# A change to a kernel

A Trainium2 kernel in raw Bass. Each change is traced through the code before it is run; then its result is given, and at the end why.

## The inputs

From the reference program:

~~~python
D_MODEL = 1024
BATCH = 1
SEQ = 512
DEPTH = 1
N_MIXERS = 4
QBLOCK = 128
NORM_EPS = 1e-6
NEG_BIG = -1e30
F32 = jnp.float32
DA_HEADS = 8
DA_HEAD_DIM = 64
DA_IN_WIDTH = 3 * DA_HEADS * 2 * DA_HEAD_DIM
NSA_HEADS = 16
NSA_KV_GROUPS = 2
NSA_HEAD_DIM = 64
NSA_QBLOCK = 64
CMP_BLOCK = 32
CMP_STRIDE = 16
CMP_HIDDEN = 256
SEL_BLOCK = 64
N_SELECT = 8
WINDOW = 512
NSA_IN_WIDTH = NSA_HEADS * NSA_HEAD_DIM + 6 * NSA_KV_GROUPS * NSA_HEAD_DIM + 3 * NSA_HEADS
GDN_HEADS = 8
GDN_HEAD_DIM = 128
GDN_CHUNK = 64
GDN_IN_WIDTH = 4 * GDN_HEADS * GDN_HEAD_DIM + 2 * GDN_HEADS
CONV_WIDTH = 4
LRU_WIDTH = D_MODEL
LRU_BLOCKS = 4
LRU_C = 8.0
N_GROUPS = 4
EXPERTS_PER_GROUP = 4
N_EXPERTS = N_GROUPS * EXPERTS_PER_GROUP
TOP_K_IN_GROUP = 2
D_EXPERT = 512
CTX_LEN = 256
GRID_W = 64
F_WIDTH = D_MODEL // 2
F_GROUPS = 4
F_GROUP_DIM = F_WIDTH // F_GROUPS
HEAD_DIM = 64
NA_WIDTH = D_MODEL - F_WIDTH
NA_HEADS = NA_WIDTH // HEAD_DIM
MIX_WIDTH = F_WIDTH + NA_WIDTH
WIN_ROWS_MAX = 8
def setup_inputs(seed=0):
    out = dict(first_inputs(seed))
    for name, value in second_inputs(seed + 1).items():
        if name != "x":
            out[name + "_2"] = value
    return out
def setup_inputs(seed=0):
    import zlib
    import numpy as np
    out = dict(_drawn_inputs(seed))
    spreads = {}
    factors = {'norm_ffn': 2.993,
     'da_q_norm': 4.668,
     'da_k_norm': 3.983,
     'da_lambda_q1': 2.874,
     'da_lambda_k2': 7.724,
     'da_subln': 3.412,
     'moe_b_group': 4.564,
     'moe_b_router': 8.0,
     'ctx_2': 2.855,
     'norm_g_2': 7.559,
     'b_ada_2': 3.702,
     'q_norm_g_2': 8.0,
     'k_norm_g_2': 8.0,
     'rel_bias_2': 40.174}
    for name, (base, spread) in spreads.items():
        noise = np.random.default_rng([zlib.crc32(name.encode()), seed]).standard_normal(out[name].shape)
        drawn = base * np.exp(spread * noise) if base else spread * noise
        out[name] = jnp.asarray(drawn.astype(out[name].dtype))
    for name, factor in factors.items():
        out[name] = (out[name] * factor).astype(out[name].dtype)
    return out
~~~

## The kernel

This version passes the check below. Parts that the changes do not touch are left out, as marked.

~~~python
from contextlib import ExitStack
import numpy as np
import concourse.bass as bass
from concourse import mybir
ALU = mybir.AluOpType
ACT = mybir.ActivationFunctionType
AX = mybir.AxisListType
F32 = mybir.dt.float32
I32 = mybir.dt.int32
U32 = mybir.dt.uint32
P = 128
SEQ, D = 512, 1024
TT = SEQ // P
KD = D // P
LAST = SEQ - P
EPS = 1e-6
HEADS, DH = 8, 64
CH = 512
QK_CHUNKS = 4
LAMBDA_INIT = 0.2
BIG = 1e30
GROUPS, PER_GROUP = 4, 4
EXPERTS = GROUPS * PER_GROUP
F = 512
FC = F // P
CAP, SUB = 96, 32
PASSES = 3
QUADS = EXPERTS // 4
SETS = QUADS * PASSES
SPILL = 10
ROWS = (SETS + SPILL) * P
TO_SUB = 1.5 * SUB * 2.0 ** 23
CTX = 256
CT = CTX // P
GRID = 64
ROWS_G = SEQ // GRID
H2 = 8
W2 = 512
QC, KC = 16, 32
KEY_COL = [0, 8, 24, 32]
SHIFT = [16, 8, 8, 0]
MASK = [0, 1, 1, 2]
REL_W = 63
FREQ = SEQ // 2 + 1
PARTS = {"f_in": 0, "f_gate": 1, "q": 2, "k": 3, "v": 4, "na_gate": 5}
SLOTS = 6
W_IN, W_OUT, W_MOE = 0, (6, 9), 10
ADA_CHUNKS = 6
ADA_ROWS_BEHIND = {("q1", 4): 0, ("k0", 1): 1, ("k0", 6): 2, ("k1", 4): 3, ("k1", 6): 4, ("unit", 16): 5}
ADA_SLOT = [4, 5, 1, 1, 2, 1]
UNITS_FIRST = 18
V_STEPS = 16
def unit(j):
    if j < QK_CHUNKS * TT:
        return divmod(j, TT)
    t, c = divmod(j - QK_CHUNKS * TT, 2)
    return QK_CHUNKS + c, t
def kernel_program(nc, A, out):
    with ExitStack() as ctx:
        build(nc, ctx, A, out)
def attention_steps(s):
    todo = []
    pair, second = divmod(s, 2)
    if s == 14:
        todo.append(("oT0", 0))
    if s < V_STEPS:
        todo.append(("v", 3 * pair + second))
    if s == 14:
        todo.append(("oT1", 0))
    if s < TT * HEADS:
        todo.append(("scores", s))
    if s == 10:
        todo.append(("o_first", 0))
    if 1 <= s <= TT * HEADS:
        todo.append(("pd", s - 1))
    if 2 <= s < TT * HEADS + 2:
        todo.append(("pdT", s - 2))
# ... lines 78 to 99 left out
ATTENTION_STEPS = HEADS * TT + 16
# ... lines 101 to 119 left out
def x_set_in(m, s):
    return s + 1 if m == 0 and s < PASSES - 1 else None
SUB_SETS = 4 * SETS
def moe_tile(s, j):
    q, p = divmod(s, PASSES)
    return q, (4 * p + j) // PASSES
FIRST_LOADS = [(0, 0), (1, 0), (0, 1), (0, 2), (0, 3), (1, 1)]
def moe_load(q, m, r):
    return W_MOE + (FIRST_LOADS.index((m, r)) if (q, m, r) < (1, 0, 0) and (m, r) in FIRST_LOADS else 12 * q + 4 * m + r)
# ... lines 129 to 131 left out
SEVEN = ("q1", "k0", "k1"), ("v", "q", "u", "ng", "fg")
HALF = SEQ // 2
PRODUCTS = [("A11", "B11"), ("A12", "B21"), ("S2", "T2"), ("S1", "T1"), ("S3", "T3"), ("S4", "B22"), ("A22", "T4")]
SUMS_BEHIND = [None, 5, 1, 4, 3, 6, 7]
SUM_OF = {1: ("c11", 3, "c22"), 2: ("c22", 4, "c12"), 3: ("c22", 5, "c21"), 4: ("c21", 4, "c22"),
          5: ("c11", 2, "c11"), 6: ("c12", 6, "c12"), 7: ("c21", 7, "c21")}
Q_BLOCKS = [(1, 1), (0, 0), (0, 1), (1, 0)]
QK_T_BEHIND = {("q1", 2): [3], ("q1", 7): [4], ("k0", 1): [5], ("k0", 2): [6], ("k0", 3): [7], ("k0", 7): [8],
               ("k1", 1): [9], ("k1", 2): [10], ("k1", 3): [11], ("k1", 7): [12], ("unit", 16): [13, 14],
               ("unit", 17): [15]}
HEADS_T_BEHIND = {("v", 2): 5, ("q", 7): 6, ("u", 1): 7, ("u", 2): 8, ("u", 3): 9}
PAIRS = TT * H2 // 2
def last_rows_in(what, t, k):
    return 2 * t + k // 4 if what == "ck" and k % 4 == 3 else None
def x3_tile_in(what, t):
    return t + 1 if what == "k" and t < TT - 1 else None
MIXER_STEPS = PAIRS // 2 + 1
OUT_LAST = [(0, 2), (2, 4), (4, 8)]
BEFORE_PT = [[], [("fourier", 2)], [("fourier", 4)], [("fourier", 5)],
             [("out_f", 0)], [("out_f", 1)], [("out_f", 2)], [("out_last", 0)], []]
AMID_PT = [[("fourier", 1)], [("fourier", 3)], [("fourier_rest", 4)], [("fourier_rest", 5)],
           [("out_f_rest", 0)], [("out_f_rest", 1)], [("out_f_rest", 2)], [("out_last", 1)], []]
EVEN, ODD = FREQ // 2 + 1, FREQ // 2
# ... lines 155 to 179 left out
def build(nc, ctx, A, out):
    def sb(name, shape, dt=F32):
        return ctx.enter_context(nc.sbuf_tensor(name, shape, dt))
    def sem(name):
        return ctx.enter_context(nc.semaphore(name))
# ... lines 185 to 189 left out
    ring = sb("ring", [P, SLOTS, 4096])
# ... lines 191 to 195 left out
    tri = sb("tri", [P, P])
    ones = sb("ones", [P, P])
    g_x = sb("g_x", [P, D])
    dist = g_x[:, 0:512]
# ... lines 200 to 315 left out
    xn_d = nc.dram_tensor("xn_d", (SEQ, D), F32).ap()
    xq_d = nc.dram_tensor("xq_d", (SEQ, D), F32).ap()
    xn_quarters = xq_d.rearrange("t (q c) -> (t q) c", q=4)
    ids_d = nc.dram_tensor("ids_d", (ROWS, 1), I32).ap()
    y_d = nc.dram_tensor("y_d", (ROWS, D), F32).ap()
    v_d = nc.dram_tensor("v_d", (SEQ, W2), F32).ap()
    psum = ctx.enter_context(nc.psum_tensor("psum", [P, 8, 512], F32))
    SC = [psum[:, 0:2, :], psum[:, 2:4, :]]
    TP = [psum[:, 4, :], psum[:, 5, :]]
    MM = [psum[:, 6, :], psum[:, 7, :]]
# ... lines 326 to 330 left out
    def book(c, *key):
        turn[(c, *key)] = count[c]
        count[c] += 1
# ... lines 334 to 337 left out
    def book_behind(*place):
        for j in QK_T_BEHIND.get(place, []):
            book("tp", "qkT", j)
        if place in ADA_ROWS_BEHIND:
            book("tp", "ada_rows", ADA_ROWS_BEHIND[place])
# ... lines 343 to 390 left out
    for t in range(TT):
        book("sc", "last", t)
    for i, item in enumerate(PROJ2):
        if item == ("ck", 1):
            book("tp", "x3T", 0)
# ... lines 396 to 431 left out
    def buf(c, n):
        return bufs[c][n % 2]
    x_half = {"A11": x3T[:, 0:4, 0:HALF], "A12": x3T[:, 4:8, 0:HALF], "A21": x3T[:, 0:4, HALF:SEQ],
              "A22": x3T[:, 4:8, HALF:SEQ], **{f"S{n + 1}": s_sum[:, n] for n in range(4)}}
    source = {"ck": "k", "k": "k", "v": "v", "q": "q", "u": "f_in", "ng": "na_gate", "fg": "f_gate"}
    def w_half(what):
        i = SEVEN[0].index(what) + 1 if what in SEVEN[0] else slot_of[source[what]][0]
        w = ring[:, i, :].rearrange("p (k n) -> p k n", k=KD)
        lo, hi = w[:, 0:4, :], w[:, 4:8, :]
        return {"B11": lo[:, :, 0:256], "B12": lo[:, :, 256:512], "B21": hi[:, :, 0:256], "B22": hi[:, :, 256:512],
                "T1": t_sum[what][:, 0], "T2": t_sum[what][:, 1], "T3": lo[:, :, 256:512], "T4": lo[:, :, 0:256]}
    def bank(f, j, step):
        n = 7 * j + step - 1
        b = sc_before % 2 if f else 0
        return [SC[b][:, 0, :], SC[1 - b][:, 0, :], SC[1 - b][:, 1, :], MM[0], MM[1], SC[b][:, 1, :]][n % 6]
    def claim(eng, c, n, more=0):
        if n >= 2:
            eng.wait_ge(free[c][n % 2], more + n // 2)
    def filled(eng, c, n, more=0):
        eng.wait_ge(full[c][n % 2], more + (n // 2 + 1))
    def drained(eng, c, n, more=0):
        eng.wait_ge(free[c][n % 2], more + (n // 2 + 1))
    def fill(ins, c, n):
        ins.then_inc(full[c][n % 2], 1)
    def drain(ins, c, n):
        ins.then_inc(free[c][n % 2], 1)
    x_loaded = [sem(f"x_loaded{t}") for t in range(TT)]
    gain_loaded = sem("gain_loaded")
    first_landed = sem("first_landed")
    early_loaded, late_loaded = sem("early_loaded"), sem("late_loaded")
    w_landed = [sem(f"w_landed{i}") for i in range(SLOTS)]
    pool_consts = sem("pool_consts")
    dve_done, act_done, pool_done = sem("dve_done"), sem("act_done"), sem("pool_done")
    ssq_ready = sem("ssq_ready")
    ms_ready = sem("ms_ready")
    rstd_ready = sem("rstd_ready")
    gains_scaled = sem("gains_scaled")
    sq_ready = sem("sq_ready")
    qk_ms_ready = sem("qk_ms_ready")
    qk_rstd_ready = sem("qk_rstd_ready")
    lam_sum, lam_exp = sem("lam_sum"), sem("lam_exp")
    q_scale_ready = sem("q_scale_ready")
    exp_ready = sem("exp_ready")
    pd_ready = sem("pd_ready")
    o_sq_ready = sem("o_sq_ready")
    o_ms_ready, o_rstd_ready = sem("o_ms_ready"), sem("o_rstd_ready")
    o_norm_ready = sem("o_norm_ready")
    xs2_ready = sem("xs2_ready")
    w_rt_ready = sem("w_rt_ready")
    ge_in, ge_out = sem("ge_in"), sem("ge_out")
    sel_ready = sem("sel_ready")
    rows_ready = sem("rows_ready")
    y_zeroed = sem("y_zeroed")
# ... lines 485 to 522 left out
    mix_ready = sem("mix_ready")
    out_ready = sem("out_ready")
    product_done = [sem(f"product_done{f}") for f in range(2)]
    s_ready, t_ready = ([sem(f"{name}{f}") for f in range(2)] for name in ("s_ready", "t_ready"))
    p1_copied = [sem(f"p1_copied{f}") for f in range(2)]
    sum_done = [sem(f"sum_done{f}") for f in range(2)]
    qk_scaled = sem("qk_scaled")
    diag_ready, rstd_row_ready, h_scaled = sem("diag_ready"), sem("rstd_row_ready"), sem("h_scaled")
    q_scaled = sem("q_scaled")
    gate_done = sem("gate_done")
    u_ready = sem("u_ready")
    def spill_count(eng):
        eng.wait_ge(spill_ready, 1)
        return eng.value_load(spill_i[0:1, SPILL:SPILL + 1], min_val=0, max_val=SPILL)
    block = ctx.enter_context(nc.Block())
    @block.sync
    def _(sp):
        def load(i, src, k=KD):
            dst = ring[:, i % SLOTS, :].rearrange("p (k n) -> p k n", k=k)
            sp.dma_start(dst, src).then_inc(w_landed[i % SLOTS], 16)
        w_in = A["da_w_in"][0].rearrange("(k p) n -> p k n", p=P)
        for t in range(TT):
            sp.dma_start(x[:, t, :], A["x"][0, t * P:(t + 1) * P, :]).then_inc(x_loaded[t], 16)
            if t == 0:
                for b in range(2):
                    ks = slice(4 * b, 4 * b + 4)
                    sp.dma_start(ring[:, W_IN, :].rearrange("p (k n) -> p k n", k=KD)[:, ks, :],
                                 w_in[:, ks, 0:CH]).then_inc(first_landed if b == 0 else w_landed[W_IN], 16)
        w_ada = A["w_ada_2"][0].rearrange("(k p) n -> p k n", p=P)
        def load_ada(c):
            sp.dma_start(ring[:, ADA_SLOT[c], :].rearrange("p (k n) -> p k n", k=KD),
                         w_ada[:, :, c * 512:(c + 1) * 512]).then_inc(ada_landed[c], 16)
        for c in range(1, 4):
            load(W_IN + c, w_in[:, :, c * CH:(c + 1) * CH])
        load_ada(0)
        load_ada(1)
        with nc.allow_non_contiguous_dma(reason="small vectors laid along partitions"):
            sp.dma_start(cond[:, :, 0], A["c_2"][0].rearrange("(k p) -> p k", p=P)).then_inc(second_loaded, 16)
            sp.dma_start(cond[:, :, 1], A["c_ctx_2"].rearrange("(k p) -> p k", p=P)).then_inc(second_loaded, 16)
            sp.dma_start(b_ada[:], A["b_ada_2"][0].rearrange("(k p) -> p k", p=P)).then_inc(second_loaded, 16)
            sp.dma_start(norm_g[:], A["norm_g_2"][0].rearrange("(k p) -> p k", p=P)).then_inc(second_loaded, 16)
            for n, name in enumerate(("q_norm_g_2", "k_norm_g_2")):
                for c in range(2):
                    sp.dma_start(qk_gain2[c * DH:(c + 1) * DH, n:n + 1],
                                 A[name].rearrange("a d -> d a")).then_inc(second_loaded, 16)
            sp.dma_start(mask[:], A["mask"]).then_inc(second_loaded, 16)
            sp.dma_start(chan[:], A["chan"]).then_inc(second_loaded, 16)
        w_out = A["da_w_out"][0].rearrange("(k p) n -> p k n", p=P)
        with nc.allow_non_contiguous_dma(reason="small vectors laid along partitions"):
            sp.dma_start(gain2[:], A["norm_ffn"][0].rearrange("(p k) -> p k", p=P)).then_inc(late_loaded, 16)
            sp.dma_start(sub_gain[:], A["da_subln"].rearrange("a d -> d a")).then_inc(late_loaded, 16)
            for n, name in enumerate(("da_lambda_q1", "da_lambda_q2", "da_lambda_k1", "da_lambda_k2")):
                sp.dma_start(lam_in[:, n, :], A[name].broadcast_to([P, DH])).then_inc(late_loaded, 16)
            sp.dma_start(w_rt[:, :, 0:GROUPS], A["moe_w_group"][0].rearrange("(p k) g -> p k g", p=P)).then_inc(late_loaded, 16)
# ... lines 577 to 579 left out
        filled(sp, "tp", turn["tp", "ada_rows", 0])
        load(W_IN + 4, w_in[:, :, 4 * CH:5 * CH])
        sp.wait_ge(product_done[0], 7)
        load_ada(2)
        filled(sp, "tp", turn["tp", "ada_rows", 1])
        load(W_IN + 5, w_in[:, :, 5 * CH:6 * CH])
        filled(sp, "tp", turn["tp", "ada_rows", 2])
        load_ada(3)
# ... lines 588 to 592 left out
        for c in range(2):
            load(W_OUT[c], w_out[:, :, c * CH:(c + 1) * CH])
        def matrix(m, e):
            name = ("moe_w_gate", "moe_w_up", "moe_w_down")[m]
            src = A[name][0, e] if isinstance(e, int) else A[name][0, bass.ds(e, 1)].rearrange("a r n -> (a r) n")
            return src.rearrange("(p k) n -> p k n", p=P)
        def used(q, m, r):
            n = PASSES * q + min(r, PASSES - 1)
            if m == 2:
                filled(sp, "sc", turn["sc", "down", n])
            else:
                filled(sp, "mm", turn["mm", ("gate", "up")[m], n])
# ... lines 605 to 608 left out
        order = sorted(((q, m, r) for q in range(QUADS) for m in range(3) for r in range(4)), key=lambda e: moe_load(*e))
        for i in [0, 1, 4, 2, 5, 3, *range(SLOTS, len(order))]:
            q, m, r = order[i]
            if i == 2:
# ... lines 613 to 633 left out
        with sp.If(spills > 0):
            with sp.Fori(0, SPILL) as o:
                with sp.If(spills > o):
                    e = sp.value_load(spill_i[0:1, bass.ds(o, 1)], min_val=0, max_val=EXPERTS - 1)
                    for m, (k, dst) in enumerate(((KD, ring[:, 1, :]), (KD, ring[:, 2, :]), (FC, ring[:, 1, :]))):
                        if m == 0:
                            sp.wait_ge(spill_pe, 4 * o + 1)
# ... lines 641 to 643 left out
        def load2(name, src, k=KD, n=512):
            i, _ = slot_of[name]
            sp.dma_start(ring[:, i, 0:k * n].rearrange("p (k n) -> p k n", k=k), src).then_inc(w_landed[i], 16)
        w_in2 = A["w_in_2"][0].rearrange("(k p) n -> p k n", p=P)
        for c, name in enumerate(("k", "v", "q", "f_in", "na_gate", "f_gate")):
            if c < 3:
                if c < 2:
# ... lines 651 to 667 left out
        i, _ = slot_of["dft_sin"]
        for a in range(2):
            sp.dma_start(dft_in[:, a], A["dft"][a, 0:SEQ // 2, :].rearrange("(k p) n -> p k n", p=P)).then_inc(w_landed[i], 16)
        sp.wait_ge(product_done[1], 7 * 4)
        load2("w_four", A["w_four_2"][0].rearrange("(k p) n -> p k n", p=P), 4)
# ... lines 673 to 686 left out
        for t in range(TT):
            for a in range(2):
                if a == 0:
                    sp.wait_ge(out_ready, t + 1)
                else:
                    drained(sp, "sc", turn["sc", "out", t])
                sp.dma_start(out[0, t * P:(t + 1) * P, a * CH:(a + 1) * CH],
                             x[:, t, a * CH:(a + 1) * CH]).then_inc(out_stored, 16)
        sp.wait_ge(out_stored, 2 * TT * 16)
    @block.tensor
    def _(pe):
        mm, transpose = nc.tensor.matmul, nc.tensor.transpose
        def landed(i, more=0):
            others = 1 if i >= SLOTS and i % SLOTS in (1, 2) else 0
            pe.wait_ge(w_landed[i % SLOTS], more * 16 + 16 * (i // SLOTS + 1 - others))
        def slot(i, k=KD):
            return ring[:, i % SLOTS, :].rearrange("p (k n) -> p k n", k=k)
        def transposes(n, blocks):
            for g, block_in in enumerate(blocks):
                last = transpose(buf("tp", n)[:, g * P:(g + 1) * P], block_in, ident[:])
            fill(last, "tp", n)
        def h_transposes(t):
            pe.wait_ge(x_loaded[t], 16)
            for b in range(2):
                n = turn["tp", "hT", 2 * t + b]
                claim(pe, "tp", n)
                transposes(n, [x[:, t, k * P:(k + 1) * P] for k in range(4 * b, 4 * b + 4)])
        pe.wait_ge(pool_consts, 1)
        h_transposes(0)
        def qk_transposes(j):
            if j < TT:
                drained(pe, "mm", turn["mm", "proj", j])
            else:
                pe.wait_ge(qk_scaled, j - TT + 1)
            n = turn["tp", "qkT", j]
            claim(pe, "tp", n)
            transposes(n, [pd[:, j % 2, g * P:(g + 1) * P] for g in range(4)])
        def work_behind(*place):
            for j in QK_T_BEHIND.get(place, []):
                qk_transposes(j)
            if place in ADA_ROWS_BEHIND:
                c = ADA_ROWS_BEHIND[place]
                n = turn["tp", "ada_rows", c]
                claim(pe, "tp", n)
                if c == 0:
                    pe.wait_ge(cond_ready, 1)
                pe.wait_ge(ada_landed[c], 16)
                for k in range(KD):
                    w = ring[:, ADA_SLOT[c], k * 512:(k + 1) * 512].rearrange("p (g j a) -> p g j a", g=4, j=4)
                    for j in range(4):
                        last = mm(buf("tp", n)[32 * j:32 * j + 32, 0:P].rearrange("p (g a) -> p g a", g=4),
                                  cond_pad[:, k, :], w[:, :, j, :], start=(k == 0), stop=(k == KD - 1))
                fill(last, "tp", n)
        def seven_products(f, j):
            what = SEVEN[f][j]
            w = w_half(what)
            for step, (left, right) in enumerate(PRODUCTS, 1):
                before, b_step = divmod(7 * j + step - 1 - 6, 7)
                if before >= 0 and b_step == 0:
# ... lines 746 to 761 left out
                elif step == 7:
                    pe.wait_ge(t_ready[f], 4 * j + 4)
                out_bank = bank(f, j, step)
                for a in range(2):
                    for k in range(KD // 2):
                        xk, wk = x_half[left][:, k, :], w[right][:, k, :]
                        if what in ("ng", "fg"):
                            still, moving = wk[:, a * P:(a + 1) * P], xk
                        else:
                            still, moving = xk[:, a * P:(a + 1) * P], wk
                        last = mm(out_bank[:, a * 256:(a + 1) * 256], still, moving,
                                  start=(k == 0), stop=(k == KD // 2 - 1))
                last.then_inc(product_done[f], 1)
                if f == 0:
                    work_behind(what, step)
                elif (what, step) in HEADS_T_BEHIND:
                    heads_T(HEADS_T_BEHIND[what, step])
        for i in (0, 1, 2, 3, 16, 17):
            if i == 16:
                for j in range(len(SEVEN[0])):
                    landed(W_IN + 1 + j)
                    seven_products(0, j)
                pe.wait_ge(sum_done[0], 7 * 2 + 5)
            c, t = unit(i)
            n = turn["mm", "proj", i]
            if i >= TT:
                landed(W_IN + c)
            claim(pe, "mm", n)
            for k in range(KD):
                if i == 0 and k == 0:
                    pe.wait_ge(first_landed, 16)
                if i == 0 and k == 4:
                    landed(W_IN)
                if i < TT and k % 4 == 0:
                    drained(pe, "tp", turn["tp", "hT", 2 * i + k // 4])
                last = mm(buf("mm", n), hT[:, k, t * P:(t + 1) * P], slot(W_IN + c)[:, k, :],
                          start=(k == 0), stop=(k == KD - 1))
                if i < TT - 1 and k == 5:
                    h_transposes(t + 1)
            fill(last, "mm", n)
            if 1 <= i < TT:
                qk_transposes(i - 1)
            if i == 2:
                pe.wait_ge(diag_ready, 1)
                mm(bank(0, 0, 6), ones[:], part["c11"], start=True, stop=True).then_inc(rstd_row_ready, 1)
            work_behind("unit", i)
        for s in range(ATTENTION_STEPS):
            for name, m in attention_steps(s):
                t, h = divmod(m, HEADS)
                if name == "v":
                    j, piece = UNITS_FIRST + m // 4, m % 4
                    c, t = unit(j)
                    n = turn["mm", "proj", j]
                    if piece == 0:
                        claim(pe, "mm", n)
                    for k in (2 * piece, 2 * piece + 1):
                        last = mm(buf("mm", n), hT[:, k, t * P:(t + 1) * P], slot(W_IN + c)[:, k, :],
                                  start=(k == 0), stop=(k == KD - 1))
                    if piece == 3:
                        fill(last, "mm", n)
                elif name == "scores":
# ... lines 823 to 829 left out
                    for c in range(2):
                        rows = slice(c * DH, (c + 1) * DH)
                        last = mm(buf("sc", n)[:, c, 0:(t + 1) * P], qT[rows, h, t * P:(t + 1) * P],
                                  kT[rows, h, 0:(t + 1) * P], start=True, stop=True)
                    fill(last, "sc", n)
                elif name == "pdT":
# ... lines 836 to 858 left out
                elif name == "w_out":
                    t, c, piece = m // 8, m // 4 % 2, m % 4
                    n = turn["mm", "w_out", m // 4]
                    if piece == 0:
                        claim(pe, "mm", n)
                    if m == 0 or m == 4:
                        landed(W_OUT[c])
                    if c == 0 and piece == 0:
                        drained(pe, "tp", turn["tp", "oT", 2 * t])
                        drained(pe, "tp", turn["tp", "oT", 2 * t + 1])
                    for k in (2 * piece, 2 * piece + 1):
                        last = mm(buf("mm", n), oT[:, k, t * P:(t + 1) * P], slot(W_OUT[c])[:, k, :],
                                  start=(k == 0), stop=(k == KD - 1))
                    if piece == 3:
                        fill(last, "mm", n)
                elif name == "cxT":
# ... lines 875 to 878 left out
                elif name == "xT2":
                    pe.wait_ge(xs2_ready, TT - 1)
                    for k in (2 * m, 2 * m + 1):
                        n = turn["tp", "xT2", k]
                        claim(pe, "tp", n)
                        transposes(n, [xs2[:, t, k * P:(k + 1) * P] for t in range(TT - 1)])
        def cv_products(lo, hi):
            n = turn["sc", "cv"]
            if lo == 0:
                claim(pe, "sc", n)
                pe.wait_ge(cv_w_landed, 16)
                drained(pe, "tp", turn["tp", "cxT", 2])
                drained(pe, "tp", turn["tp", "cxT", 3])
            for piece in range(lo, hi):
                t, k = divmod(piece, KD)
                last = mm(buf("sc", n)[:, t, :], cxT[:, k, t * P:(t + 1) * P], ring[:, 1, k * 512:(k + 1) * 512],
                          start=(k == 0), stop=(k == KD - 1))
            if hi == CT * KD:
                fill(last, "sc", n)
        pe.wait_ge(w_rt_ready, 1)
# ... lines 899 to 919 left out
        for c in range(2):
            n = turn["mm", "g_x", c]
            claim(pe, "mm", n)
            fill(mm(buf("mm", n), ones[:], o_sb[:, c * 512:(c + 1) * 512], start=True, stop=True), "mm", n)
        cv_products(0, 4)
        n = turn["mm", "places"]
# ... lines 926 to 928 left out
        for i in range(TT + 1):
            last = mm(buf("mm", n)[:, 0:(TT + 1) * 16], tri[:] if i == 0 else ones[:],
                      sel_pad[:, TT - i:2 * TT + 1 - i, :], start=(i == 0), stop=(i == TT))
        fill(last, "mm", n)
# ... lines 933 to 941 left out
        def gate_or_up(m, s):
# ... lines 943 to 947 left out
            for q, r in (tiles[0], tiles[3]):
                landed(moe_load(q, m, r))
            for k in range(KD):
                for j, (q, r) in enumerate(tiles):
                    rows = slice(SUB * j, SUB * (j + 1))
                    last = mm(buf("mm", n)[rows, :], x_part[:, j, k, :], slot(moe_load(q, m, r))[:, k, :],
                              start=(k == 0), stop=(k == KD - 1))
            fill(last, "mm", n)
        def hid_transposes(s):
            drained(pe, "mm", turn["mm", "up", s])
            n = turn["tp", "hid", s]
            claim(pe, "tp", n)
            transposes(n, [hid[:, s % 2, g * P:(g + 1) * P] for g in range(FC)])
        def down(s):
# ... lines 962 to 965 left out
            for q, r in (tiles[0], tiles[3]):
                landed(moe_load(q, 2, r))
            for m in range(2):
                for f in range(FC):
                    for j, (q, r) in enumerate(tiles):
                        rows = slice(SUB * j, SUB * (j + 1))
                        last = mm(buf("sc", n)[rows, m, :], hidT[:, s % 3, f * P + SUB * j:f * P + SUB * (j + 1)],
                                  slot(moe_load(q, 2, r), FC)[:, f, m * CH:(m + 1) * CH],
                                  start=(f == 0), stop=(f == FC - 1))
            fill(last, "sc", n)
# ... lines 976 to 994 left out
        with pe.If(spills > 0):
# ... lines 996 to 999 left out
            with pe.Fori(0, SPILL) as o:
                with pe.If(spills > o):
# ... lines 1002 to 1007 left out
                    pe.wait_ge(spill_w, 48 * o + 32)
                    for m, w in enumerate((ring[:, 1, :], ring[:, 2, :])):
                        for k in range(KD):
                            last = mm(SC[0][:, m, :], xgT[:, 0, k, :], w[:, k * 512:(k + 1) * 512],
# ... lines 1012 to 1019 left out
                    for m in range(2):
                        for f in range(FC):
                            last = mm(SC[1][:, m, :], hidT[:, 0, f * P:(f + 1) * P],
                                      ring[:, 1, f * D + m * CH:f * D + (m + 1) * CH], start=(f == 0), stop=(f == FC - 1))
                    last.then_inc(spill_pe, 1)
            pe.wait_ge(spills_done, 1)
        def chunk2(name, k=KD, n=512):
            i, landings = slot_of[name]
            pe.wait_ge(w_landed[i], landings)
            return ring[:, i, 0:k * n].rearrange("p (k n) -> p k n", k=k)
        def x3_transposes(t):
            pe.wait_ge(xs3_ready, t + 1)
            for b in range(2):
                n = turn["tp", "x3T", 2 * t + b]
                claim(pe, "tp", n)
                transposes(n, [xs3[:, t, k * P:(k + 1) * P] for k in range(4 * b, 4 * b + 4)])
        def last_rows(t):
            n = turn["sc", "last", t]
            claim(pe, "sc", n)
            if t == 0:
                drained(pe, "mm", turn["mm", "last_T"])
                drained(pe, "sc", turn["sc", "down", SETS - 1])
            for c in range(2):
                last = mm(buf("sc", n)[:, c, :], last_pick[:, t * P:(t + 1) * P],
                          y_last[:, c * 512:(c + 1) * 512], start=True, stop=True)
            fill(last, "sc", n)
        for i, (what, t) in enumerate(PROJ2):
            n = turn["mm", what, t]
            claim(pe, "mm", n)
            w = chunk2(source[what])
            for k in range(KD):
                tile = slice(t * P, (t + 1) * P)
                if what == "k" and k % 4 == 0:
                    drained(pe, "tp", turn["tp", "x3T", 2 * t + k // 4])
# ... lines 1054 to 1068 left out
        def heads_T(j):
            if j < len(PROJ2):
                drained(pe, "mm", turn["mm", *QK2[j]])
            else:
                pe.wait_ge(q_scaled, j - len(PROJ2) + 1)
            n = turn["tp", "qkT2", j]
            claim(pe, "tp", n)
            transposes(n, [pd[:, j % 2, g * P:(g + 1) * P] for g in range(4)])
        for j, what in enumerate(SEVEN[1]):
            chunk2(source[what])
            if j == 0:
# ... lines 1080 to 1082 left out
        def out_products(n, t, first, halves=(0, 1)):
            if halves[0] == 0:
                claim(pe, "sc", n)
            for a in halves:
                w = gated_chunk(a)
                for k in range(first, first + 4):
                    last = mm(buf("sc", n)[:, a, :], mixT[:, k, t * P:(t + 1) * P], w[:, k, :],
                              start=(k == first), stop=(k == first + 3))
                if a == 0 and first == 4:
                    last.then_inc(out_half, 1)
            if halves[-1] == 1:
                fill(last, "sc", n)
        def out_last(piece):
            n, t = turn["sc", "out_f", TT - 1], TT - 1
            if piece == 0:
                claim(pe, "sc", n)
            for i in range(*OUT_LAST[piece]):
                a, k = divmod(i, 4)
                last = mm(buf("sc", n)[:, a, :], mixT[:, k, t * P:(t + 1) * P], gated_chunk(a)[:, k, :],
                          start=(k == 0), stop=(k == 3))
            if piece == 2:
                fill(last, "sc", n)
        def gated_chunk(a):
            i, _ = slot_of[f"w_out{a}"]
            pe.wait_ge(w_out_gated, KD * (a + 1))
            return ring[:, i, :].rearrange("p (k n) -> p k n", k=KD)
# ... lines 1109 to 1204 left out
    def _(act):
        S = nc.scalar
# ... lines 1207 to 1215 left out
        def v_copy(i):
            c, t = unit(i)
            n = turn["mm", "proj", i]
            filled(act, "mm", n)
            drain(S.copy(v[:, t, (c - QK_CHUNKS) * CH:(c - QK_CHUNKS + 1) * CH], buf("mm", n)), "mm", n)
# ... lines 1221 to 1239 left out
        def copies_behind(*place):
            for j in QK_T_BEHIND.get(place, []):
                qk_copy(j)
        def first_squares(j, src):
            if j >= 2:
                act.wait_ge(qk_ms_ready, j - 1)
            if j < TT:
                act.wait_ge(rstd_ready, j + 1)
                ins = S.activation(pT[:, j % 2, :], src, ACT.Square, scale=rstd[:, j:j + 1])
            else:
                ins = S.activation(pT[:, j % 2, :], src, ACT.Square)
            ins.then_inc(sq_ready, 1)
# ... lines 1252 to 1260 left out
        for j, what in enumerate(SEVEN[0]):
# ... lines 1262 to 1264 left out
            else:
                act.wait_ge(qk_scaled, 4 * (j - 1) + 2)
            S.copy(part["c11"], bank(0, j, 1)).then_inc(p1_copied[0], 1)
            for step in (1, 2, 3, 4):
                copies_behind(what, step)
# ... lines 1270 to 1283 left out
        def norm2_squares(t):
            for c in range(2):
                drained(act, "mm", turn["mm", "w_out", 2 * t + c])
            S.activation(xs2[:, t, :], x[:, t, :], ACT.Square, accum_out=ssq[:, 4 + t:5 + t]).then_inc(ssq_ready, 1)
# ... lines 1288 to 1358 left out
        def y_copy(s):
            n = turn["sc", "down", s]
            filled(act, "sc", n)
            if s == SETS - 1:
                drain(S.copy(y_last.rearrange("p (m n) -> p m n", m=2), buf("sc", n)), "sc", n)
                return
            if s >= 2:
                act.wait_ge(y_stored[s % 2], 16 * (s // 2))
            drain(S.copy(y_sb[:, s % 2, :].rearrange("p (m n) -> p m n", m=2), buf("sc", n)), "sc", n)
            drained(act, "sc", n)
            act.dma_start(y_d[s * P:(s + 1) * P, :], y_sb[:, s % 2, :]).then_inc(y_stored[s % 2], 16)
# ... lines 1370 to 1407 left out
        def qk_squares(j):
            n = turn["mm", *QK2[j]]
            filled(act, "mm", n)
            if j >= 2:
                act.wait_ge(qk_ms_ready, qk_from + j - 1)
            S.activation(pT[:, j % 2, :], buf("mm", n), ACT.Square).then_inc(sq_ready, 1)
        def norm3_squares(t):
            act.wait_ge(x2_ready, t + 1)
            if t >= 1:
                act.wait_ge(ssq_ready, 8 + t)
            S.activation(s_buf[:, 0].rearrange("p a n -> p (a n)"), x[:, t, :], ACT.Square,
                         accum_out=ssq[:, t:t + 1]).then_inc(ssq_ready, 1)
        def x3_scaled(t):
            n = turn["tp", "x3T", 2 * t]
            filled(act, "tp", n)
            for k in range(4):
                last = S.activation(x3T[:, k, t * P:(t + 1) * P], buf("tp", n)[:, k * P:(k + 1) * P], ACT.Identity,
                                    bias=mod_sh[:, 0, k:k + 1], scale=mod_g[:, 0, k:k + 1])
            drain(last, "tp", n)
        def block_squares(j, src):
            act.wait_ge(qk_ms_ready, qk_from + j - 1)
            S.activation(pT[:, j % 2, :], src, ACT.Square).then_inc(sq_ready, 1)
# ... lines 1430 to 1457 left out
        def summed(n):
            act.wait_ge(sum_done[1], 7 * j + n)
        def silu(n, dst, src):
            th, ch = Q_BLOCKS[n]
            rows = dst[:, 2 * ch:2 * ch + 2, th * HALF:(th + 1) * HALF]
            S.activation(rows, src.rearrange("p (f n) -> p f n", f=2), ACT.Silu).then_inc(gate_done, 1)
        for j, what in enumerate(SEVEN[1]):
# ... lines 1465 to 1471 left out
            elif j == 4:
                act.wait_ge(gate_done, 4)
            S.copy(part["c11"], bank(1, j, 1)).then_inc(p1_copied[1], 1)
            if what == "v":
                heads_T(5)
# ... lines 1477 to 1526 left out
    def _(dve):
        V = nc.vector
        links = [0]
        def link(ins):
            links[0] += 1
            ins.then_inc(dve_done, 1)
            dve.wait_ge(dve_done, links[0])
        def norm1(t):
            dve.wait_ge(ssq_ready, t + 1)
            V.tensor_scalar(ms[:, t:t + 1], ssq[:, t:t + 1], 1.0 / D, EPS, ALU.mult, ALU.add).then_inc(ms_ready, 1)
        def h_copies(t):
            for b in range(2):
                n = turn["tp", "hT", 2 * t + b]
                filled(dve, "tp", n)
                drain(V.tensor_tensor(hT[:, 4 * b:4 * b + 4, t * P:(t + 1) * P],
                                      buf("tp", n).rearrange("p (k n) -> p k n", k=4),
                                      gain1[:, 4 * b:4 * b + 4].unsqueeze(2).to_broadcast([P, 4, P]), ALU.mult), "tp", n)
# ... lines 1544 to 1567 left out
        def ada_sums(*place):
            if place in ada_in:
                ada_out(ada_in[place])
        def first_lambda():
            dve.wait_ge(late_loaded, 10 * 16)
            link(V.tensor_tensor(lam_pr[:], lam_in[:, 0:2, :], lam_in[:, 2:4, :], ALU.mult))
            V.tensor_reduce(lam[:, 0:2], lam_pr[:], AX.X, ALU.add).then_inc(lam_sum, 1)
        def half_sum(f, j, n):
# ... lines 1576 to 1578 left out
            if n == 1 and f == 0:
                dve.wait_ge(w_landed[j + 1], 16)
            elif n == 1:
                i, landings = slot_of[source[SEVEN[f][j]]]
                dve.wait_ge(w_landed[i], landings)
            elif n == 2:
                dve.wait_ge(t_ready[f], 4 * j + 1)
# ... lines 1586 to 1589 left out
        def row_sum(f, n):
            left, right, op = {1: ("A21", "A22", ALU.add), 2: ("S1", "A11", ALU.subtract),
                               3: ("A11", "A21", ALU.subtract), 4: ("A12", "S2", ALU.subtract)}[n]
            if n == 1 and f == 0:
                dve.wait_ge(h_scaled, TT)
            elif n == 1:
                drained(dve, "tp", turn["tp", "x3T", 2 * (TT - 1)])
                drained(dve, "tp", turn["tp", "x3T", 2 * (TT - 1) + 1])
            elif n in (2, 4):
                dve.wait_ge(s_ready[f], 1 if n == 2 else 2)
            V.tensor_tensor(x_half[f"S{n}"], x_half[left], x_half[right], op).then_inc(s_ready[f], 1)
        two = lambda ap: ap.rearrange("p (t n) -> p t n", t=2)
        def block_sum(f, j, n, dst=None):
            left, step, out = SUM_OF[n]
            dve.wait_ge(product_done[f], 7 * j + step)
            if n == 1:
                dve.wait_ge(p1_copied[f], j + 1)
            elif n in (2, 4):
                dve.wait_ge(sum_done[f], 7 * j + n - 1)
            V.tensor_tensor(two(part[out]) if dst is None else dst, two(part[left]), two(bank(f, j, step)),
                            ALU.add).then_inc(sum_done[f], 1)
# ... lines 1611 to 1641 left out
        def scale_rows(t):
            filled(dve, "mm", turn["mm", "proj", t])
            dve.wait_ge(rstd_row_ready, 1)
            rows = hT[:, :, t * P:(t + 1) * P]
            V.tensor_tensor(rows, rows, bank(0, 0, 6)[:, t * P:(t + 1) * P].unsqueeze(1).to_broadcast([P, KD, P]),
                            ALU.mult).then_inc(h_scaled, 1)
# ... lines 1648 to 1728 left out
        def norm2(tiles):
            for t in tiles:
                dve.wait_ge(ssq_ready, 4 + t + 1)
                V.tensor_scalar(ms[:, 4 + t:5 + t], ssq[:, 4 + t:5 + t], 1.0 / D, EPS, ALU.mult, ALU.add).then_inc(ms_ready, 1)
            for t in tiles:
                dve.wait_ge(rstd_ready, 4 + t + 1)
                V.tensor_scalar(xs2[:, t, :].rearrange("p (k q) -> p q k", k=KD),
                                x[:, t, :].rearrange("p (q k) -> p q k", k=KD),
                                rstd[:, 4 + t:5 + t], None, ALU.mult).then_inc(xs2_ready, 1)
# ... lines 1738 to 1788 left out
                    drain(V.tensor_tensor(xt, xt, buf("mm", n), ALU.add), "mm", n)
# ... lines 1790 to 1812 left out
        def wide(ap, k):
            return ap.unsqueeze(2).to_broadcast([P, TT, k])
        n = turn["mm", "router"]
        filled(dve, "mm", n)
        drain(V.tensor_tensor(logit[:], buf("mm", n)[:, 0:TT * 20].rearrange("p (t e) -> p t e", t=TT),
                              b_rt[:].unsqueeze(1).to_broadcast([P, TT, 20]), ALU.add), "mm", n)
        drained(dve, "mm", n)
        dve.wait_ge(pool_consts, 3)
        def first_of_max(out_ap, values, top, k=4):
            link(V.tensor_tensor(r_b[:], values, wide(top, k), ALU.is_equal))
            link(V.tensor_tensor(r_c[:], r_b[:], prio[:].unsqueeze(1).to_broadcast([P, TT, k]), ALU.mult))
            link(V.tensor_reduce(r_m[:, 5, :], r_c[:], AX.X, ALU.max))
            link(V.tensor_tensor(out_ap, r_c[:], wide(r_m[:, 5, :], k), ALU.is_equal))
# ... lines 1826 to 1856 left out
        drain(V.tensor_copy(place, buf("mm", n)[:, 0:(TT + 1) * 16].rearrange("p (t e) -> p t e", e=16)), "mm", n)
# ... lines 1858 to 1878 left out
        drain(V.tensor_scalar(idx[:, 0:SUB_SETS], buf("mm", n)[:, 0:SUB_SETS], 4.0, quarter[:], ALU.mult, ALU.add),
              "mm", n)
# ... lines 1881 to 1887 left out
        before = s_buf[:, 0, 0, 0:SPILL * EXPERTS].rearrange("p (o e) -> p o e", o=SPILL)
# ... lines 1889 to 1907 left out
        def last_picks():
            link(V.tensor_scalar(slot_f[:], at_row, -1.0, float((SETS - 1) * P), ALU.mult, ALU.add))
            for i in range(2 * TT):
                c, t = i % 2, i // 2
                j = c * TT + t
                V.tensor_scalar(slot_pick[:, j, :], slots_iota, slot_f[:, j:j + 1], weight[:, c, t:t + 1],
                                ALU.is_equal, ALU.mult).then_inc(last_ready, 1)
# ... lines 1915 to 1933 left out
        def by_row(ap):
            return ap.rearrange("p (q k) -> p q k", k=FC)
# ... lines 1936 to 1964 left out
        def add_gathered(t, ranks=(0, 1)):
            for c in ranks:
                dve.wait_ge(yg_ready[(2 * t + c) % 4], 16 * ((2 * t + c) // 4 + 1))
                link(V.scalar_tensor_tensor(out=x[:, t, :], in0=yg[(2 * t + c) % 4], scalar=weight[:, c, t:t + 1],
                                            in1=x[:, t, :], op0=ALU.mult, op1=ALU.add))
            if ranks[-1] == 1:
                dve.sem_inc(yg_used, 1)
        def add_last(t):
            n = turn["sc", "last", t]
            filled(dve, "sc", n)
            xt = x[:, t, :].rearrange("p (c n) -> p c n", c=2)
            drain(V.tensor_tensor(xt, xt, buf("sc", n), ALU.add), "sc", n)
            drained(dve, "sc", n)
            dve.sem_inc(x2_ready, 1)
        qk_from = QK_CHUNKS * TT
        def norm3_mean(t):
            dve.wait_ge(ssq_ready, 8 + t + 1)
            V.tensor_scalar(ms[:, t:t + 1], ssq[:, t:t + 1], 1.0 / D, EPS, ALU.mult, ALU.add).then_inc(ms_ready, 1)
        def norm3(t):
            dve.wait_ge(rstd_ready, 8 + t + 1)
            V.tensor_scalar(xs3[:, t, :], x[:, t, :], rstd[:, t:t + 1], None, ALU.mult).then_inc(xs3_ready, 1)
        def x3_scaled(t):
            n = turn["tp", "x3T", 2 * t + 1]
            filled(dve, "tp", n)
            for k in range(4, KD):
                last = V.tensor_scalar(x3T[:, k, t * P:(t + 1) * P], buf("tp", n)[:, (k - 4) * P:(k - 3) * P],
                                       mod_g[:, 0, k:k + 1], mod_sh[:, 0, k:k + 1], ALU.mult, ALU.add)
            drain(last, "tp", n)
        def qk_mean(j):
            b = j % 2
            dve.wait_ge(sq_ready, qk_from + j + 1)
            link(V.tensor_reduce(qk_st[:, b, 0, :], pT[:, b, :].rearrange("p (g d) -> p g d", d=DH), AX.X, ALU.add))
            V.tensor_scalar(qk_st[:, b, 1, :], qk_st[:, b, 0, :], 1.0 / DH, EPS, ALU.mult, ALU.add).then_inc(qk_ms_ready, 1)
        def qk_scale(j, src):
            b = j % 2
            dve.wait_ge(qk_rstd_ready, qk_from + j + 1)
            if j >= 2:
                filled(dve, "tp", turn["tp", "qkT2", j - 2])
            return V.tensor_tensor(pd[:, b, :].rearrange("p (g d) -> p g d", d=DH),
                                   src.rearrange("p (g d) -> p g d", d=DH),
                                   qk_st[:, b, 2, :].unsqueeze(2).to_broadcast([P, 8, DH]), ALU.mult)
        def qk_scale_unit(j):
            n = turn["mm", *QK2[j]]
            filled(dve, "mm", n)
            drain(qk_scale(j, buf("mm", n)), "mm", n)
# ... lines 2010 to 2104 left out
        def mirrored(m, n):
            y = yT[:, 2 * (m - 2):2 * (m - 2) + 2, :]
            even, odd = buf("sc", n)[:, :, 0:EVEN], buf("sc", n)[:, :, 256:384]
            sin_even = sin_part[:, 2 * (m - 2):2 * (m - 2) + 2, 1:128]
            sin_odd = sin_part[:, 2 * (m - 2):2 * (m - 2) + 2, 256:384]
            filled(dve, "sc", n)
            dve.wait_ge(sin_ready, m - 1)
            V.tensor_copy(y[:, :, 0:257:256], even[:, :, 0:EVEN:EVEN - 1])
            V.tensor_tensor(y[:, :, 2:255:2], even[:, :, 1:128], sin_even, ALU.add)
            V.tensor_tensor(y[:, :, 258:511:2], even[:, :, 1:128][:, :, ::-1], sin_even[:, :, ::-1], ALU.subtract)
            V.tensor_tensor(y[:, :, 1:256:2], odd, sin_odd, ALU.add)
            drain(V.tensor_tensor(y[:, :, 257:512:2], odd[:, :, ::-1], sin_odd[:, :, ::-1], ALU.subtract), "sc", n)
        def add_out_f(n, t):
            filled(dve, "sc", n)
            xt = x[:, t, :].rearrange("p (a n) -> p a n", a=2)
            drain(V.tensor_tensor(xt, xt, buf("sc", n), ALU.add), "sc", n)
            drained(dve, "sc", n)
        def add_out(n, t, a):
            if a == 0:
                dve.wait_ge(out_half, t + 1)
            else:
                filled(dve, "sc", n)
            xt = x[:, t, a * CH:(a + 1) * CH]
            ins = V.tensor_tensor(xt, xt, buf("sc", n)[:, a, :], ALU.add)
            if a == 0:
                ins.then_inc(out_ready, 1)
                dve.wait_ge(out_ready, t + 1)
            else:
                drain(ins, "sc", n)
# ... lines 2134 to 2174 left out
                    ins = V.tensor_tensor(grid(mixT[:, 4:8, :]), back(buf("mm", n_o)), scaled, ALU.mult)
# ... lines 2176 to 2181 left out
    def _(pool):
        G = nc.gpsimd
        links = [0]
        def link(ins):
            links[0] += 1
            ins.then_inc(pool_done, 1)
            pool.wait_ge(pool_done, links[0])
        link(G.memset(half[:], -0.5))
        link(G.memset(ones[:], 1.0))
# ... lines 2191 to 2195 left out
        def power(dst, src, width, signal):
            G.tensor_tensor(dst, src, half[:, 0:width], ALU.pow).then_inc(signal, 1)
        def norm1_power(t):
            pool.wait_ge(ms_ready, t + 1)
            power(rstd[:, t:t + 1], ms[:, t:t + 1], 1, rstd_ready)
# ... lines 2201 to 2232 left out
        def norm2_power(t):
            pool.wait_ge(ms_ready, TT + t + 1)
            power(rstd[:, 4 + t:5 + t], ms[:, 4 + t:5 + t], 1, rstd_ready)
# ... lines 2236 to 2240 left out
        for t_last, tiles in ((TT - 2, range(TT - 1)), (TT - 1, [TT - 1])):
            norm2_power(t_last)
            if t_last == TT - 2:
                G.iota(sub_from, pattern=[[SUB, SUB_SETS]], base=0, channel_multiplier=0,
                       allow_small_or_imprecise_dtypes=True)
                G.iota(slots_iota, pattern=[[-1, P]], base=0, channel_multiplier=0,
                       allow_small_or_imprecise_dtypes=True).then_inc(iota_ready, 1)
            for t in tiles:
                pool.wait_ge(xs2_ready, t + 1)
# ... lines 2250 to 2282 left out
        def gather_rows(t):
            if t >= 2:
                pool.wait_ge(yg_used, t - 1)
            for c in range(2):
                i = 2 * t + c
                pool.indirect_dma_start(out=yg[i % 4], out_offset=None, in_=y_d,
                                        in_offset=bass.IndirectOffsetOnAxis(ap=row_i[:, c, t:t + 1], axis=0)
                                        ).then_inc(yg_ready[i % 4], 16)
        def norm3_power(t):
            pool.wait_ge(ms_ready, 8 + t + 1)
            power(rstd[:, t:t + 1], ms[:, t:t + 1], 1, rstd_ready)
        def qk_power(j):
            pool.wait_ge(qk_ms_ready, QK_CHUNKS * TT + j + 1)
            power(qk_st[:, j % 2, 2, :], qk_st[:, j % 2, 1, :], 8, qk_rstd_ready)
# ... lines 2297 to 2305 left out
        def bias_table(i):
            shift = (16, 8, 0)[i]
            G.tensor_tensor(bias[i].rearrange("p (h r n) -> p r h n", h=H2, r=ROWS_G),
                            mask[:, i, :].unsqueeze(1).unsqueeze(1).to_broadcast([P, ROWS_G, H2, KC]),
                            rel[:, :, :, shift:shift + KC], ALU.subtract).then_inc(bias_ready, 1)
        for j in range(CT, len(QK2)):
            qk_power(j)
            if j == len(QK2) - 1:
# ... lines 2314 to 2319 left out
                i, landings = slot_of["dft_sin"]
                pool.wait_ge(w_landed[i], landings)
                G.tensor_copy(dft[:, :, 0, 0:EVEN], dft_in[:, 0, :, 0:FREQ:2])
                G.tensor_copy(dft[:, :, 0, EVEN:256], dft_in[:, 1, :, 2:FREQ - 1:2])
# ... lines 2324 to 2330 left out
        for a in range(2):
            i, landings = slot_of[f"w_out{a}"]
            pool.wait_ge(w_landed[i], landings)
            drained(pool, "mm", turn["mm", "g_x", a])
            for k in range(KD):
                w = ring[:, i, k * CH:(k + 1) * CH]
                G.tensor_tensor(w, w, g_x[:, a * CH:(a + 1) * CH], ALU.mult).then_inc(w_out_gated, 1)
_NAMES = ["x", "norm_mix", "norm_ffn", "da_w_in", "da_q_norm", "da_k_norm", "da_lambda_q1", "da_lambda_k1",
          "da_lambda_q2", "da_lambda_k2", "da_subln", "da_w_out", "moe_w_group", "moe_b_group", "moe_w_router",
# ... lines 2340 to 2356 left out
def kernel(**inputs):
# ... lines 2358 to 2363 left out
    for name in _NAMES:
        a = _np.ascontiguousarray(inputs[name])
        arrays[f"in_{name}"] = a
        A[name] = nc.dram_tensor(f"in_{name}", a.shape, _mybir.dt.from_np(a.dtype), kind="ExternalInput").ap()
# ... lines 2368 to 2370 left out
    for name, a in {"rel_pad": rel_pad, **_shape_constants()}.items():
        arrays[f"in_{name}"] = a
        A[name] = nc.dram_tensor(f"in_{name}", a.shape, _mybir.dt.from_np(a.dtype), kind="ExternalInput").ap()
    out = nc.dram_tensor("out_0", (1, SEQ, D), F32, kind="ExternalOutput").ap()
# ... lines 2375 to 2378 left out
~~~

## The check

Each version is built for the chip and then run in the instruction-level simulator with its race detector on. The run must end, and the outputs must be finite and agree with the reference within bounds. A version can fail by a data race, a semaphore race, a deadlock, NaN or inf, wrong values, a read of memory that it has not written, or a refusal by the build. The simulator fills memory that was never written with NaN and refuses most reads of bytes that still belong to an earlier tile. The race detector takes semaphore waits and drains, with what follows from them, as order. Queue order serves between TensorE's matmuls and transposes, except in the row-tile case below; on another engine it does not order a compute instruction's write after an earlier compute instruction's read, whatever the distance. It also counts as data races, when nothing orders them, two engines on one PSUM bank and 32-partition quadrant, reads included; two matmuls from different row tiles of one tiling mode into one bank and quadrant; and two Pool instructions in which different Q7 cores both read or both write the same 16 partitions, the cores being counted from each operand's start partition. A wait on an engine's compute instruction covers its earlier compute instructions. Most reads of SBUF or PSUM bytes last written under another tensor's name are refused, padding included.

## Change 1, to the kernel above

~~~diff
--- before.py
+++ after.py
@@ -50,6 +50,7 @@
 ADA_SLOT = [4, 5, 1, 1, 2, 1]
 UNITS_FIRST = 18
 V_STEPS = 16
+FIRST_PARTS = [(0, 2), (2, 4), (4, 8)]
 def unit(j):
     if j < QK_CHUNKS * TT:
         return divmod(j, TT)
@@ -544,10 +545,9 @@
         for t in range(TT):
             sp.dma_start(x[:, t, :], A["x"][0, t * P:(t + 1) * P, :]).then_inc(x_loaded[t], 16)
             if t == 0:
-                for b in range(2):
-                    ks = slice(4 * b, 4 * b + 4)
-                    sp.dma_start(ring[:, W_IN, :].rearrange("p (k n) -> p k n", k=KD)[:, ks, :],
-                                 w_in[:, ks, 0:CH]).then_inc(first_landed if b == 0 else w_landed[W_IN], 16)
+                for lo, hi in FIRST_PARTS:
+                    sp.dma_start(ring[:, W_IN, :].rearrange("p (k n) -> p k n", k=KD)[:, lo:hi, :],
+                                 w_in[:, lo:hi, 0:CH]).then_inc(first_landed if hi < KD else w_landed[W_IN], 16)
         w_ada = A["w_ada_2"][0].rearrange("(k p) n -> p k n", p=P)
         def load_ada(c):
             sp.dma_start(ring[:, ADA_SLOT[c], :].rearrange("p (k n) -> p k n", k=KD),
@@ -711,8 +711,14 @@
                 n = turn["tp", "hT", 2 * t + b]
                 claim(pe, "tp", n)
                 transposes(n, [x[:, t, k * P:(k + 1) * P] for k in range(4 * b, 4 * b + 4)])
+        def keep_busy(times):
+            for _ in range(times):
+                mm(bank(0, 0, 6)[:, 0:P], ones[:], ones[:], start=True, stop=True)
+        pe.wait_ge(pool_done, 2)
+        keep_busy(8)
         pe.wait_ge(pool_consts, 1)
         h_transposes(0)
+        keep_busy(3)
         def qk_transposes(j):
             if j < TT:
                 drained(pe, "mm", turn["mm", "proj", j])
@@ -788,10 +794,11 @@
                 landed(W_IN + c)
             claim(pe, "mm", n)
             for k in range(KD):
-                if i == 0 and k == 0:
-                    pe.wait_ge(first_landed, 16)
-                if i == 0 and k == 4:
-                    landed(W_IN)
+                for piece, (lo, hi) in enumerate(FIRST_PARTS):
+                    if i == 0 and k == lo and hi < KD:
+                        pe.wait_ge(first_landed, 16 * (piece + 1))
+                    elif i == 0 and k == lo:
+                        landed(W_IN)
                 if i < TT and k % 4 == 0:
                     drained(pe, "tp", turn["tp", "hT", 2 * i + k // 4])
                 last = mm(buf("mm", n), hT[:, k, t * P:(t + 1) * P], slot(W_IN + c)[:, k, :],
~~~

### Trace

1. Hunks in order.
 - `FIRST_PARTS = [(0, 2), (2, 4), (4, 8)]`: a new Python constant.
 - SP: the load of ring slot 0 goes from two DMAs (k 0..3, k 4..7) to three (k 0..1, 2..3, 4..7). The semaphores are `first_landed`, `first_landed`, `w_landed[W_IN]`.
 - TensorE: `keep_busy` adds matmuls of `ones` by `ones` into `bank(0, 0, 6)[:, 0:P]`, 8 behind a wait `pool_done >= 2` and 3 after `h_transposes(0)`.
 - TensorE: unit 0's k loop now waits at k = 0, 2 and 4.

2. Do the three DMAs cover the slot? `lo:hi` gives 0:2, 2:4, 4:8 on both sides, so the destinations are [128, 2, 512], [128, 2, 512] and [128, 4, 512]. Together they make up all 8 k chunks without overlap. The source slices have the same shapes. This closes on the constant itself.

3. Semaphore totals. `hi < KD` holds for hi = 2 and hi = 4, so `first_landed` receives 16 + 16 = 32. hi = 8 goes to `w_landed[0]`, which receives 16. `landed(0)` computes others = 0 and waits for 16 * (0 + 0 + 1) = 16. The count for slot 0 is therefore as before, and later printed users of that semaphore meet the same total.

4. `keep_busy` operands. Who writes `ones` before the first read? Pool runs `link(G.memset(half[:], -0.5))` and then `link(G.memset(ones[:], 1.0))`. Each link adds 1 to `pool_done` and waits for it, so the value 2 comes only from the memset of `ones`. Later links only raise it further. `pe.wait_ge(pool_done, 2)` therefore covers `ones`, and no different increment can supply that 2.

5. `keep_busy` destination. `bank(0, 0, 6)` gives n = 7 * 0 + 6 - 1 = 5 and n % 6 = 5, hence `SC[b][:, 1, :]` with b = `sc_before % 2`, which is PSUM bank 1 or 3. The output is 128 fp32 columns on 128 partitions, fp32 in one bank, as TensorE requires. `bank`, `SC` and `mm` are bound before the call.

6. Does anything else touch that bank at this time? `h_transposes(0)` writes TP, banks 4 and 5. `proj` unit 0 writes an MM bank, 6 or 7. The first printed use of the keep-busy bank is `mm(bank(0, 0, 6), ones[:], part["c11"], start=True, stop=True)`, also on TensorE, and it covers the whole bank with `start=True`. Its reader `scale_rows` waits for `rstd_row_ready`. The scratch sums are overwritten before anyone reads them, all matmuls here span the full array, and queue order serves between them. No PSUM conflict arises from these lines.

7. Could the early wait deadlock? Pool's two memsets depend on nothing printed, and `pool_consts` was already waited for next. TensorE only pauses briefly. The 3 later matmuls carry no wait. This closes.

8. The k loop by hand for i = 0.
 - k = 0: piece 0 has lo = 0 and hi = 2, so `wait_ge(first_landed, 16)`. Pieces 1 and 2 do not match.
 - k = 1: nothing matches.
 - k = 2: piece 1 gives `wait_ge(first_landed, 32)`.
 - k = 4: piece 2 has hi = 8, so the `elif` runs `landed(W_IN)`.
 - k = 5..7: nothing.
 For i > 0 both tests are false, and `landed(W_IN + c)` stays in place for i >= TT. Every chunk has a wait at its first k.

9. Is the 16 at k = 0 tied to the first DMA? SP issues the second piece directly after the first; no wait separates them. Both are in flight and both end in `then_inc(first_landed, 16)`. The Trainium skill's page "DMA: Bandwidth & Descriptors" says that a DMA's 16 is made of separate +1s from engines that finish independently. It also says that with two DMAs in flight on one semaphore the lower threshold can pass before the earlier one has landed. Here 10 increments from piece 0 and 6 from piece 1 already read 16.

10. Does the shared SP queue order the two completions? The same page states that completion is not FIFO per issuing engine, and asks for a semaphore per in-flight slot. So nothing makes the first sixteen increments belong to k 0..1. Matmul k = 0 reads `slot(0)[:, 0, :]` behind that wait, and bytes of piece 0 may still be missing.

11. Does another wait before k = 0 close it? `drained(pe, "tp", turn["tp", "hT", 0])` follows from x tile 0 through the transposes and DVE. `x_loaded[0]` belongs to an earlier, different DMA and says nothing about the ring pieces. `claim(pe, "mm", n)` concerns PSUM. Nothing closes the gap.

12. Contrast with the removed form: `first_landed` had one DMA and one threshold of 16. Two other shared semaphores, `late_loaded` at 10 * 16 and `out_stored` at 2 * TT * 16, are waited for at their full total, where any mix of increments means all have landed. The new 32 is such a total; the new 16 is not.

13. Weighing. The scratch matmuls, shapes, totals and wait coverage close. What remains is the intermediate threshold 16 on `first_landed`, which increments of two unordered DMAs can meet. It stands at the first projection matmul on every schedule. The same gap leaves the ring read at k = 0 unordered with its write, but the wait itself is the first thing at fault. Values would probably come out right in simulated time. The forecast is a semaphore race at `pe.wait_ge(first_landed, 16)`.

Verdict before the run: it fails with a semaphore race (chance of passing: 7 in 100).

### Result

The version failed with a semaphore race.

~~~text
SemaphoreRace: PE (I-381) waits for semaphore $117 first_landed >= 16, which can be met by SP (I-53) (incremented it to 16) and also by SP (I-54) (incremented it to 32): on hardware the wait may pass after either.
~~~

## Trying a fix

Steps 9 and 10 found it: the PE wait `first_landed >= 16` can be met through SP (I-53) or SP (I-54), the two DMAs whose increments make up 32. Each needs its own semaphore, awaited at 16; waiting for 32 first would undo the split.

~~~diff
--- before.py
+++ after.py
@@ -459,5 +459,5 @@
     x_loaded = [sem(f"x_loaded{t}") for t in range(TT)]
     gain_loaded = sem("gain_loaded")
-    first_landed = sem("first_landed")
+    first_landed = [sem(f"first_landed{i}") for i in range(len(FIRST_PARTS) - 1)]
     early_loaded, late_loaded = sem("early_loaded"), sem("late_loaded")
     w_landed = [sem(f"w_landed{i}") for i in range(SLOTS)]
@@ -546,7 +546,7 @@
             sp.dma_start(x[:, t, :], A["x"][0, t * P:(t + 1) * P, :]).then_inc(x_loaded[t], 16)
             if t == 0:
-                for lo, hi in FIRST_PARTS:
+                for piece, (lo, hi) in enumerate(FIRST_PARTS):
                     sp.dma_start(ring[:, W_IN, :].rearrange("p (k n) -> p k n", k=KD)[:, lo:hi, :],
-                                 w_in[:, lo:hi, 0:CH]).then_inc(first_landed if hi < KD else w_landed[W_IN], 16)
+                                 w_in[:, lo:hi, 0:CH]).then_inc(first_landed[piece] if hi < KD else w_landed[W_IN], 16)
         w_ada = A["w_ada_2"][0].rearrange("(k p) n -> p k n", p=P)
         def load_ada(c):
@@ -797,5 +797,5 @@
                 for piece, (lo, hi) in enumerate(FIRST_PARTS):
                     if i == 0 and k == lo and hi < KD:
-                        pe.wait_ge(first_landed, 16 * (piece + 1))
+                        pe.wait_ge(first_landed[piece], 16)
                     elif i == 0 and k == lo:
                         landed(W_IN)
~~~

Each of the first two pieces now ends on its own semaphore, whose total is 16, so each wait names exactly one DMA. The third piece keeps `w_landed[W_IN]`. The patch adds one semaphore to the budget, and a left-out use of the old name would break the build; both risks look small. The scratch matmuls could hide a second fault, but their operand and bank orders hold in the printed lines. Chance of passing: 90 in 100.

The patched version passed the check.

The run confirms that the separate semaphores remove the race and that nothing hidden behind it fails in the simulator; the patched version was not run on a chip. The patch cures the fault: each wait for 16 now counts one DMA in full. It keeps the three pieces in flight together, the waits at k = 0, 2 and 4 and `keep_busy`, and costs one more semaphore.

## Why change 1 failed

The deciding rule is the one that steps 9 and 10 take from the Trainium skill's page "DMA: Bandwidth & Descriptors": of two DMAs in flight on one semaphore, only the full total shows what has landed. Before the change `first_landed` had a single DMA, so its 16 was that total. By that page a chip is exposed too: the matmuls at k = 0 and 1 could read ring slot 0 before the bytes arrive.

The trace in hindsight. The forecast was right, by the real cause. Steps 9 and 10 decided it, and step 12 rightly set the lower threshold apart from full totals. The patched version keeps `keep_busy` and the three pieces, so what steps 2, 4, 6 and 7 conclude agrees with its pass. Step 5 erred on the bank: in `b = sc_before % 2 if f else 0` an f of 0 gives b = 0, so `bank(0, 0, 6)` is PSUM bank 1 and never bank 3. The argument of step 6 holds for bank 1 unchanged. Step 6 spoke only for printed lines, with parts of `seven_products` and other TensorE code left out; the pass settles that for the simulator only. That values would probably come out right in simulated time, in step 13, was a guess; no run shows it.

To carry over. When a load is split into more DMAs that share a completion semaphore, check each wait below the total: unless the later DMA's increments are ordered after that wait, or after the increments that it counts, the lower threshold does not identify which has landed.
